# A change to a kernel

A Trainium2 kernel in raw Bass. Each change is traced through the code before it is run; then its result is given, and at the end why.

## The inputs

From the reference program:

~~~python
D_MODEL = 1024
BATCH = 1
SEQ = 128
DEPTH = 2
DEC_BATCH = 1
DEC_SEQ = 256
PAST_LEN = 128
GRID_W = 64
N_EVEN = (DEPTH + 1) // 2
N_ODD = DEPTH // 2
EPS = 1e-6
Q_BLOCK = 128
ROPE_THETA = 10000.0
SSD_HEADS = 16
SSD_HEADDIM = 64
SSD_INNER = SSD_HEADS * SSD_HEADDIM
SSD_GROUPS = 2
SSD_STATE = 64
SSD_CONV = 3
SSD_CHUNK = 128
SSD_CONV_DIM = SSD_INNER + 2 * SSD_GROUPS * SSD_STATE
MLA_HEADS = 8
MLA_Q_LORA = 256
MLA_KV_LORA = 128
MLA_NOPE = 64
MLA_ROPE = 32
MLA_V = 64
MLA_QK = MLA_NOPE + MLA_ROPE
EVEN_SPLITS = (SSD_INNER,
               SSD_INNER + SSD_CONV_DIM,
               SSD_INNER + SSD_CONV_DIM + SSD_HEADS,
               SSD_INNER + SSD_CONV_DIM + SSD_HEADS + MLA_Q_LORA)
E_IN = EVEN_SPLITS[-1] + MLA_KV_LORA + MLA_ROPE
E_OUT = SSD_INNER + MLA_HEADS * MLA_V
GQA_HEADS = 16
GQA_KV_HEADS = 4
GQA_HEAD_DIM = 64
ODD_SPLITS = (GQA_HEADS * GQA_HEAD_DIM, (GQA_HEADS + GQA_KV_HEADS) * GQA_HEAD_DIM)
O_OUT = GQA_HEADS * GQA_HEAD_DIM
TOP_K = 2
~~~

The reference program's inputs, by name, type and shape:

~~~text
x_prompt: float32 [1, 128, 1024]
x_sample: float32 [1, 256, 1024]
c: float32 [1, 1024]
state_ssd_fwd: float32 [1, 1, 16, 64, 64]
state_ssd_bwd: float32 [1, 1, 16, 64, 64]
cache_mla_ckv: float32 [1, 1, 128, 128]
cache_mla_kpe: float32 [1, 1, 128, 32]
cache_gqa_k: float32 [1, 1, 128, 4, 64]
cache_gqa_v: float32 [1, 1, 128, 4, 64]
c_ctx: float32 [1024]
g_mix: float32 [2, 1024]
g_ffn: float32 [2, 1024]
w_ada: float32 [2, 1024, 6144]
b_ada: float32 [2, 6144]
w_router: float32 [1024, 16]
router_bias: float32 [16]
w_exp_gate: float32 [2, 16, 1024, 256]
w_exp_up: float32 [2, 16, 1024, 256]
w_exp_down: float32 [2, 16, 256, 1024]
w_in_even: float32 [1, 1024, 2736]
ssd_conv_w: float32 [1, 3, 1280]
ssd_conv_b: float32 [1, 1280]
ssd_a_log_fwd: float32 [1, 16]
ssd_a_log_bwd: float32 [1, 16]
ssd_dt_bias_fwd: float32 [1, 16]
ssd_dt_bias_bwd: float32 [1, 16]
ssd_d: float32 [1, 16]
ssd_norm: float32 [1, 1024]
mla_q_a_norm: float32 [1, 256]
mla_w_q_b: float32 [1, 256, 768]
mla_kv_a_norm: float32 [1, 128]
mla_w_kv_b: float32 [1, 128, 1024]
mla_q_norm: float32 [1, 96]
mla_k_norm: float32 [1, 96]
w_out_even: float32 [1, 1536, 1024]
w_in_odd: float32 [1, 1024, 1536]
gqa_q_norm: float32 [1, 64]
gqa_k_norm: float32 [1, 64]
w_out_odd: float32 [1, 1024, 1024]
~~~

## The kernel

This version passes the check below. Parts that the changes do not touch are left out, as marked.

~~~python
from contextlib import ExitStack
import numpy as np
import concourse.bass as bass
from concourse import mybir
P = 128
D = 1024
DC = D // P
T = 384
NT = T // P
DEPTH = 2
EPS = 1e-6
HS, PS, NS = 16, 64, 64
HG = HS // 2
# ... lines 14 to 16 left out
NE, NG, GS, FE = 16, 4, 4, 256
GRID_W = 64
THETA = 10000.0
CONV_C = 10
SLOT = 3072
RING = 8
N_ADA, N_INE, N_OUTE, N_MOE, N_INO, N_OUTO = 16, 7, 4, 32, 4, 3
# ... lines 24 to 31 stand in the diff
S_MOE1 = S_OUTO + N_OUTO
N_SLOTS = S_MOE1 + N_MOE
BIG = 1e30
SMALL = [("ident", P), ("ones", P), ("cond", 2 * DC), ("g_mix", DEPTH * DC), ("b_ada", DEPTH * 48), ("tri_f", P), ("tri_b", P), ("mask_f", P), ("mask_b", P),
         ("cos_e", 2 * ROPE), ("sin_e", 2 * ROPE), ("cos_o", 2 * HD), ("sin_o", 2 * HD),
# ... lines 37 to 43 stand in the diff
for _n, _w in SMALL:
    OFF[_n] = (_at, _w)
    _at += _w
N_SMALL = _at
N_SMALL_FIRST = OFF["tri_f"][0]
def build(nc, small_d, x_d, w_d, y_d, stf_d, stb_d, ckv_d, kpe_d, gk_d, gv_d):
# ... lines 50 to 53 left out
    MUL, ADD, MAX, MIN, EQ = ALU.mult, ALU.add, ALU.max, ALU.min, ALU.is_equal
    ctx = ExitStack()
    with ctx:
        sb = lambda name, n: ctx.enter_context(nc.sbuf_tensor(name, [P, n], f32))
        sem = lambda name: ctx.enter_context(nc.semaphore(name))
        ring = ctx.enter_context(nc.sbuf_tensor("ring", [P, RING, SLOT], f32))
        xT = ctx.enter_context(nc.sbuf_tensor("xT", [P, DC, T], f32))
        hTt = sb("hT", DC * T)
# ... lines 62 to 67 left out
        def sm(name):
            o, w = OFF[name]
            return small[:, o:o + w]
        ident, ones = sm("ident"), sm("ones")
        tri = [sm("tri_f"), sm("tri_b")]
        mask = [sm("mask_f"), sm("mask_b")]
# ... lines 74 to 80 left out
        mod = [misc[:, 0:96], misc[:, 96:192]]
        condS = misc[:, 192:208]
        AB = misc[:, 208:240]
        ssd_r = misc[:, 240:241]
        zs, xc, oTy, oTm, lat, dk, e_sm = region(0, 3072, CONV_C * 385, 3072, 1536, 1152, 144, 1000)
        TAIL = 3072 + CONV_C * 385 + 3072 + 1536 + 1152 + 144 + 1000
# ... lines 87 to 92 stand in the diff
        oTm3 = oTm.rearrange("p (c t) -> p c t", c=4)
        latT = lat.rearrange("p (c t) -> p c t", c=3)
        dk3 = dk.rearrange("p (t n) -> p t n", t=NT)
        e96 = [e_sm[:, 96 * i:96 * i + 96] for i in range(10)]
        xdt = [hTt[:, 0:1024], hTt[:, 1024:2048]]
        xtok = hTt[:, 2048:3072]
# ... lines 99 to 102 left out
        h0 = [sm("h0")[:, 0:512], sm("h0")[:, 512:1024]]
# ... lines 104 to 111 left out
        m_att = region(3072 + CONV_C * 385 + 3072 + 1536, 4 * 384, 2 * 896, 24, 24)
# ... lines 113 to 124 left out
        htok, xg, xgT, S_sb, sel, yacc, sil, act_b, actT, rt = region(
            0, NT * D, D, NT * D, NT * T, NT * P, NT * D, 512, 512, 512, 1100)
# ... lines 127 to 131 left out
        rtT = sel[0:NE, 0:T]
        rt3 = [rt[:, 720 + 3 * i:720 + 3 * i + 3] for i in range(8)]
        gates = rt48[11]
        gates_g, pos_g = rt[:, 840:900], rt[:, 900:915]
        gslot = rt[:, 776:776 + NT * GS]
        gcur = rt[:, 824:824 + NT * GS]
        sil_of, act_of, actT_of = ([x[:, 0:256], x[:, 256:512], xg[:, 256 * i:256 * i + 256]] for i, x in enumerate((sil, act_b, actT)))
# ... lines 139 to 145 stand in the diff
            ytok_ready ysq_ready ynorm_ready ynormed yT_ready cache_keys gsq_ready ssd_done lsq_ready lr_ready latn_ready
            qt_copied qk_sq qk_r qk_ready kt_nope qkT_ready
            max_ready e_ready p_ready pt_ready pv_done o_ready x_new row_done row_copied
            qkv_ready rt_exp flags_ready
            group_found gcur_ready next_group""".split()
        S = {n: sem(n) for n in names}
        slot_full = [sem(f"slot_full{i}") for i in range(RING)]
# ... lines 153 to 172 left out
        for l in range(DEPTH):
            job(("ss", l, 0), "A")
            if l == 0:
                job(("dk",), "D")
                for c in range(CONV_C):
                    job(("xbc", c), "A")
                for c in range(3):
                    job(("lat", c), "D")
# ... lines 181 to 183 left out
                job(("cum",), "D")
# ... lines 185 to 232 left out
        RB = 5
        index = {n: i for i, (n, _) in enumerate(jobs)}
        assert len(index) == len(jobs)
        emptied, _cnt = [], {"A": 0, "D": 0}
        for n, by in jobs:
            _cnt[by] += 1
# ... lines 239 to 253 stand in the diff
        KEYS = [(0, 128), (128, 384), (128, 384)]
        XC0 = [0, 129, 257]
        TILE = [slice(P * t, P * t + P) for t in range(NT)]
        SEG = [slice(0, P), slice(P, T)]
        def by_size(engine, g, group):
            more = engine.value_load(flags[0:1, bass.ds(g * 2, 1)], min_val=0, max_val=1)
# ... lines 260 to 270 left out
        def _(sp):
            def load(n, at, wait):
                if wait is not None:
                    sp.wait_ge(S["slot_used"], wait)
                sp.dma_start(ring[:, at, :], w_d[bass.ds(n, 1), :, :].rearrange("a p n -> p (a n)")).then_inc(slot_full[at], 16)
            for n in range(RING):
                load(n, n, None)
                if n == 2:
                    sp.dma_start(xT[:, :, :], x_d).then_inc(S["in_x"], 16)
                if n == N_FIRST - 1:
                    sp.dma_start(small[:, N_SMALL_FIRST:], small_d[:, N_SMALL_FIRST:]).then_inc(S["in_small"], 16)
            with sp.Fori(1, N_SLOTS // RING) as i:
                for j in range(RING):
                    load(i * RING + j, j, i * RING + (j - RING + 1))
            for n in range(N_SLOTS // RING * RING, N_SLOTS):
                load(n, n % RING, n - RING + 1)
# ... lines 287 to 291 left out
        def _(pe):
# ... lines 293 to 301 left out
            def filled(ins):
                ins.then_inc(S["job_done"], 1)
            def slot(n):
                pe.wait_ge(slot_full[n % RING], 16 * (n // RING + 1))
                return ring[:, n % RING, :]
            def used(ins):
                ins.then_inc(S["slot_used"], 1)
            mm = pe.matmul
            def ada(n):
                if n == 0:
                    pe.wait_ge(S["cond_ready"], 1)
# ... lines 313 to 326 stand in the diff
                if n + 1 in PARTS:
                    turn_row(n)
                    pe.drain().then_inc(S["ada_done"], 1)
            def turn_row(n):
                pe.wait_ge(S["row_copied"], n + 1)
                for m in range(3):
                    c = 384 + 2 * (3 * (n % N_ADA) + m)
                    pe.transpose(ps[:, 7, c:c + 2], mod_row[0 if n >= N_FIRST else n % 2][:, P * m:P * m + P], ident[0:2, 0:2])
            def late_ada(*point):
                for n in LATE.get(point if len(point) > 1 else point[0], []):
                    ada(n)
            def sum_squares(l, i):
                b = fill("ss", l, i)
                if i:
                    pe.wait_ge(S["sq_sum"], (DC - 1) * (l + 1))
                    filled(mm(b[:, 0:T], ones, sq_acc, start=True, stop=True))
                    return
                for k in range(DC):
                    pe.wait_ge(S["sq_ready"], 2 * DC * l + k + 1)
                    ins = mm(b[:, 0:T], ones, hT[:, k, :], start=(k == 0), stop=(k == DC - 1))
                filled(ins)
            def h_chunk(l, i, k):
                pe.wait_ge(S["h_ready"], DC * (2 * l + i) + k + 1)
            def project(name, out, lhs, rhs, n=DC):
                for k in range(n):
                    ins = mm(out, lhs(k), rhs(k), start=(k == 0), stop=(k == n - 1))
                return ins
            def attention(kind, heads, q_of, k_of, v_of, places):
# ... lines 355 to 357 left out
                for u in range(NT * heads + AHEAD):
                    if u < NT * heads:
# ... lines 360 to 362 left out
                        filled(mm(b[:, 0:nk], q_of(t, h), k_of(h, k0, nk), start=True, stop=True))
# ... lines 364 to 374 left out
            def values(kind, h, base, pairs, v_of, PTb):
# ... lines 376 to 381 left out
                mm(ps[r, 5 + pair % 2, 0:P], v_of(0, h), pt[:, 0:P], start=True, stop=True)
                for k in range(NT):
                    ins = mm(ps[r, 5 + pair % 2, P:T], v_of(1 + k, h), pt[:, P + 256 * k:P + 256 * k + 256], start=(k == 0), stop=(k == NT - 1))
                ins.then_inc(S["pv_done"], 1)
            def project_out(l, n_k, cols, first, src):
                pe.wait_ge(S["o_ready"], HM // 2 + (HQ // 2 if l else 0))
                for j, n in enumerate(cols):
# ... lines 389 to 393 left out
                    pe.drain().then_inc(S["slot_used"], 1)
            def moe(l):
# ... lines 396 to 422 left out
                pe.wait_ge(S["mod_ready"], len(PARTS))
                pe.wait_ge(S["flags_ready"], l + 1)
                first = S_MOE1 if l else S_MOE0
                with pe.Fori(0, NG) as g:
                    def wait(b, step, n):
                        per = PER_GROUP[step]
                        pe.wait_ge(BLOCK[b][step], g * per + (per * NG * l + n))
                    def gather(b):
                        if b:
                            wait(b, "sel_ready", 1)
                        else:
                            pe.wait_ge(BLOCK[0]["sel_ready"], g + ((NG + 1) * l + 1))
# ... lines 435 to 441 left out
                        pe.wait_ge(S["gcur_ready"], g + ((NG + 1) * l + 1))
# ... lines 443 to 470 left out
                    def down(e, b):
                        a2 = (first + 2 * e + 1) % RING
                        at_, bank_y = (2, 6) if b else (e % 2, 4)
                        wait(b, "trc_ready", e + 1)
                        for h in range(2):
                            if e:
                                wait(b, "acc_ready", 2 * e - 1 + h)
                            for j in range(2):
                                ins = mm(ps[:, bank_y + h, :], actT_of[at_][:, P * j:P * j + P],
                                         ring[:, a2, 1024 + 1024 * j + 512 * h:1024 + 1024 * j + 512 * h + 512], start=(j == 0), stop=(j == 1))
# ... lines 481 to 486 left out
                    def scatter(b):
                        for c in range(DC):
# ... lines 489 to 492 left out
                            mm(ps[:, SC_BANK[c % 4], 0:T], yacc3[:, b, P * c:P * c + P], S_sb[:, T * b:T * b + T],
                               start=True, stop=True).then_inc(BLOCK[b]["sc_done"], 1)
                        wait(b, "sc_used", DC)
                    def group(beyond):
                        gather(0)
                        beyond(gather)
                        for e in range(GS):
                            for a in (first + 2 * e, first + 2 * e + 1):
                                pe.wait_ge(slot_full[a % RING], g * 16 + 16 * (a // RING + 1))
# ... lines 502 to 512 left out
            pe.wait_ge(S["in_first"], 16)
            for n in range(N_FIRST):
                if n == N_FIRST - 1:
                    sum_squares(0, 0)
                ada(n)
            pe.wait_ge(S["in_small"], 16)
            wdk = sm("w_dk").rearrange("p (k n) -> p k n", k=DC)
            b = fill("dk")
            for t in range(NT):
                for k in range(DC):
                    if t == 0:
                        h_chunk(0, 0, k)
# ... lines 525 to 531 stand in the diff
                        b = fill("xbc", c) if c < CONV_C else fill("lat", c - CONV_C)
                        filled(project("in", b[:, 0:T], lambda k: w[:, k, P * m:P * m + P], lambda k: hT[:, k, :]))
                if s >= 4:
                    lo = P if s == 4 else 0
                    for t in range(NT):
# ... lines 537 to 542 stand in the diff
            for d in range(2):
                ins = mm(b[:, 48 * d:48 * d + 48], tri[d], e96[3][:, 48 * d:48 * d + 48], start=True, stop=True)
            filled(ins)
            b = fill("tot")
            filled(mm(b[:, 0:96], ones, e96[3], start=True, stop=True))
            pe.wait_ge(S["lsq_ready"], 1)
            b = fill("sl", 0)
            for k in range(2):
                ins = mm(b[:, 0:T], ones, lsq[:, T * k:T * k + T], start=(k == 0), stop=(k == 1))
            filled(ins)
            b = fill("sl", 1)
            filled(mm(b[:, 0:T], ones, lsq[:, 2 * T:3 * T], start=True, stop=True))
            late_ada("cum")
            pe.wait_ge(S["xc_ready"], CONV_C)
            nfull = 0
            for i, (t, full) in enumerate(STEPS):
                c0 = XC0[t]
                for k in range(2):
                    b = fill("xt", i, k)
                    for c in range(4):
                        ins = pe.transpose(b[:, P * c:P * c + P], xc3[:, 4 * k + c, c0:c0 + P], ident)
                    filled(ins)
                b = fill("bt", i)
                filled(pe.transpose(b[:, 0:P], xc3[:, 8, c0:c0 + P], ident))
                if i == 0:
                    late_ada("state")
                if full:
                    for g in range(2):
                        b = fill("g", i, g)
                        filled(mm(b[:, 0:P], xc3[64 * g:64 * g + 64, 8, c0:c0 + P], xc3[64 * g:64 * g + 64, 9, c0:c0 + P], start=True, stop=True))
                    base = 8 * nfull
                    def cums(u):
                        q, d = u // 2, u % 2
                        b = fill("bc", i, u)
                        for h in range(4):
                            col = 48 * d + HS * t + 4 * q + h
                            ins = mm(b[:, P * h:P * h + P], e96[3][:, col:col + 1].broadcast_to([P, P]), tri[d], start=True, stop=True)
                        filled(ins)
                    def diag(u):
                        q, d = u // 2, u % 2
                        pe.wait_ge(S["s_ready"], base + u + 1)
                        for h in range(4):
                            hh = 4 * (q % 2) + h
                            ins = mm(ps[:, 5 + q // 2, 64 * hh:64 * hh + 64], dec[u % 3][:, P * h:P * h + P],
# ... lines 587 to 591 left out
                    late_ada("unit", i, -1)
                    for u in range(8):
# ... lines 594 to 596 left out
                        late_ada("unit", i, u)
# ... lines 598 to 653 left out
            for i in range(NT + 1):
                for s in range(N_INO):
                    if i < NT:
# ... lines 657 to 664 left out
                        if i == NT - 1:
                            pe.drain().then_inc(S["slot_used"], 1)
# ... lines 667 to 684 left out
        def _(act):
            n_chain, n_taken = [0], [0]
            mine = [j for j, (_, by) in enumerate(jobs) if by == "A"]
            def link(ins):
                n_chain[0] += 1
                ins.then_inc(S["chain_act"], 1)
                act.wait_ge(S["chain_act"], n_chain[0])
            def take(*name):
                j = mine[n_taken[0]]
                assert jobs[j][0] == name, (jobs[j], name)
                act.wait_ge(S["job_done"], j + 1)
                n_taken[0] += 1
                return bank(j)
            def emptied_by(ins):
                ins.then_inc(S["free_act"], 1)
            def after(name):
                act.wait_ge(S["job_done"], index[name] + 1)
# ... lines 702 to 704 left out
            act.dma_start(small[:, 0:N_SMALL_FIRST], small_d[:, 0:N_SMALL_FIRST]).then_inc(S["in_first"], 16)
            act.wait_ge(S["in_first"], 16)
            A(condS, sm("cond"), ACT.Silu).then_inc(S["cond_ready"], 1)
# ... lines 708 to 710 left out
            def root_mean_square(l, i):
                for c in range(DC):
                    if l == 0 and i == 0:
                        act.wait_ge(S["in_x"], 16)
                    else:
                        act.wait_ge(S["x_new"], DC * (2 * l + i - 1) + c + 1)
                    A(hT[:, c, :], xT[:, c, :], ACT.Square).then_inc(S["sq_ready"], 1)
                b = take("ss", l, i)
                root(rn, b[:, 0:T], D).then_inc(S["r_ready"], 1)
                act.wait_ge(S["r_ready"], 2 * l + i + 1)
                act.sem_inc(S["free_act"], 1)
            def shift(l, i):
                sh = mod[l][:, 16 * 3 * i:16 * (3 * i + 1)]
                for c in range(DC):
# ... lines 725 to 727 left out
                    ins.then_inc(S["h_ready"], 1)
            def attention(kind, heads, places):
# ... lines 730 to 733 left out
                for u in range(NT * heads + AHEAD):
                    if u < NT * heads:
# ... lines 736 to 743 left out
                        act.sem_inc(S["free_act"], 1)
                    v = u - AHEAD
                    if v >= 0:
                        h, t = v // NT, v % NT
                        b = take(kind, "pT", v)
# ... lines 749 to 757 left out
                        act.sem_inc(S["free_act"], 1)
# ... lines 759 to 761 left out
            def moe(l):
                norm(l, 1)
                b = take("rt", l)
                A(rtT, b[0:NE, 0:T], ACT.Exp, scale=-1.0).then_inc(S["rt_exp"], 1)
                act.wait_ge(S["rt_exp"], l + 1)
                act.sem_inc(S["free_act"], 1)
                for n in ("gk", "gv") if l else ():
                    act.wait_ge(outs[n], 16)
                for j in range(2 * NT):
                    b = take("htok", l, j)
                    emptied_by(act.copy(htok3[:, j // 2, 512 * (j % 2):512 * (j % 2) + 512], b[:, :]))
                act.wait_ge(S["flags_ready"], l + 1)
                with act.Fori(0, NG) as g:
                    def wait(b, step, n):
                        per = PER_GROUP[step]
                        act.wait_ge(BLOCK[b][step], g * per + (per * NG * l + n))
                    def gather(b):
# ... lines 779 to 781 left out
                        act.copy(S_sb[:, T * b:T * b + T], ps[:, 7, 0:T])
# ... lines 783 to 797 left out
                            if e:
                                turned_act(e - 1, 0)
                            silu(e, 0)
                            beyond(lambda b: both(e, b))
                        turned_act(GS - 1, 0)
                    by_size(act, g, group)
            def copy_row(n):
                late = n >= N_FIRST
                act.wait_ge(S["row_done"], n + 1)
                act.sem_inc(S["slot_used"], 1)
                act.copy(mod_row[0 if late else n % 2], ps[0:2, 7 if late else 5 + n % 2, 0:384]).then_inc(S["row_copied"], 1)
            def late_rows(*point):
                for n in LATE.get(point if len(point) > 1 else point[0], []):
                    copy_row(n)
            for n in range(N_FIRST):
                if n == N_FIRST - 1:
                    root_mean_square(0, 0)
                copy_row(n)
            shift(0, 0)
            act.wait_ge(S["in_small"], 16)
            convb = sm("conv_b")
            def conv_silu(c):
                act.wait_ge(S["xc_raw"], c + 1)
                A(xc3[:, c, :], xc3[:, c, :], ACT.Silu, bias=convb[:, c:c + 1]).then_inc(S["xc_ready"], 1)
            for c in range(CONV_C):
                b = take("xbc", c)
                if c >= 2:
                    act.wait_ge(S["xc_raw"], c - 1)
                else:
                    act.wait_ge(S["xr_used"], 1)
                act.copy(xr[c % 2][:, 1:129], b[:, 0:P])
                act.copy(xr[c % 2][:, 130:386], b[:, P:T]).then_inc(S["xr_ready"], 1)
                act.wait_ge(S["xr_ready"], c + 1)
# ... lines 831 to 843 stand in the diff
            A(e96[1], e96[1], ACT.Ln, bias=1.0).then_inc(S["e_mid"], 1)
            late_rows("dt")
            for k, n in ((0, 2 * P), (1, P)):
                b = take("sl", k)
                root(lr[k], b[:, 0:T], n).then_inc(S["lr_ready"], 1)
                act.wait_ge(S["lr_ready"], k + 1)
                act.sem_inc(S["free_act"], 1)
# ... lines 851 to 854 left out
            late_rows("cum")
            nfull = 0
            ssdn = sm("ssd_norm")
            for i, (t, full) in enumerate(STEPS):
                if i:
                    act.wait_ge(S["xtok_used"], i)
                for k in range(2):
                    b = take("xt", i, k)
                    emptied_by(act.copy(xtok[:, 512 * k:512 * k + 512], b[:, :]))
                b = take("bt", i)
                emptied_by(act.copy(Btok, b[:, 0:P]))
                act.wait_ge(S["free_act"], emptied[index[("bt", i)]][1])
                act.sem_inc(S["xtok_ready"], 1)
                if i == 0:
                    late_rows("state")
                if full:
                    for g in range(2):
                        b = take("g", i, g)
                        emptied_by(act.copy(Gs2[g], b[:, 0:P]))
                    act.wait_ge(S["free_act"], emptied[index[("g", i, 1)]][1])
                    act.sem_inc(S["g_ready"], 1)
                    for u in range(8):
                        act.wait_ge(S["seg_ready"], 8 * nfull + u + 1)
                        A(dec[u % 3], dec[u % 3], ACT.Exp).then_inc(S["dec_ready"], 1)
                        if u:
                            late_rows("unit", i, u - 2)
                    late_rows("unit", i, 6)
                    late_rows("unit", i, 7)
                    for n in LATE[("tail", i)][:1]:
# ... lines 884 to 887 left out
                    for n in LATE[("tail", i)][1:]:
                        copy_row(n)
                    for k in range(2):
                        b = take("yT", i, k)
                        for c in range(4):
                            ins = A(oTy3[:, 4 * k + c, TILE[t]], b[:, P * c:P * c + P], ACT.Copy, scale=ssdn[:, 4 * k + c:4 * k + c + 1])
                        emptied_by(ins)
                    late_rows("end", i)
                    nfull += 1
            by_head = lambda ap, n: ap.rearrange("p (h n) -> p h n", h=n)
            for k in range(N_PREP + 1):
                if k < N_PREP:
# ... lines 900 to 912 left out
                    act.sem_inc(S["qt_copied"], 1)
# ... lines 914 to 917 left out
                if k:
                    for hh in range(2):
# ... lines 920 to 924 left out
                        act.sem_inc(S["free_act"], 1)
# ... lines 926 to 930 left out
            def turn_gqa(out, *name):
# ... lines 932 to 935 left out
                act.sem_inc(S["free_act"], 1)
            for i in range(NT + 1):
                if i < NT:
                    t = ORDER[i]
                    for s in (1, 3):
# ... lines 941 to 943 left out
                        act.sem_inc(S["free_act"], 1)
# ... lines 945 to 958 left out
        def _(dve):
            n_chain, n_taken = [0], [0]
            mine = [j for j, (_, by) in enumerate(jobs) if by == "D"]
            def link(ins):
                n_chain[0] += 1
                ins.then_inc(S["chain_dve"], 1)
                dve.wait_ge(S["chain_dve"], n_chain[0])
            def take(*name):
                j = mine[n_taken[0]]
                assert jobs[j][0] == name, (jobs[j], name)
                dve.wait_ge(S["job_done"], j + 1)
                n_taken[0] += 1
                return bank(j)
            def emptied_by(ins):
                ins.then_inc(S["free_dve"], 1)
            def after(*name):
                dve.wait_ge(S["job_done"], index[name] + 1)
            tt, ts, stt = dve.tensor_tensor, dve.tensor_scalar, dve.scalar_tensor_tensor
# ... lines 977 to 982 left out
            def modulation(part):
                lo, hi = ([0] + PARTS)[part], PARTS[part]
                l, lo, hi = lo // N_ADA, 3 * (lo % N_ADA), 3 * ((hi - 1) % N_ADA + 1)
                dve.wait_ge(S["ada_done"], part + 1)
                tt(mod[l][:, 2 * lo:2 * hi].rearrange("p (c n) -> p c n", n=2), ps[:, 7, 384 + 2 * lo:384 + 2 * hi].rearrange("p (c n) -> p c n", n=2),
                   spread(sm("b_ada")[:, 48 * l + lo:48 * l + hi], 2), ADD).then_inc(S["mod_ready"], 1)
                dve.wait_ge(S["mod_ready"], part + 1)
            def normaliser(l, i):
                dve.wait_ge(S["r_ready"], 2 * l + i + 1)
# ... lines 992 to 1003 left out
            def residual(l, part, name):
                gt = mod[l][:, 16 * part:16 * part + 16]
                for c in range(DC):
# ... lines 1007 to 1011 left out
                    dve.sem_inc(S["free_dve"], 1)
# ... lines 1013 to 1023 left out
            def sum_heads(ss, sq):
                dve.tensor_reduce(ss, sq, AX.X, ADD).then_inc(S["qk_sq"], 1)
# ... lines 1026 to 1032 left out
            def attention(kind, heads, places, out):
# ... lines 1034 to 1039 left out
                for u in range(n_u + 1):
# ... lines 1041 to 1044 left out
                    if v >= 0:
# ... lines 1046 to 1049 left out
                        ts(p, p, rs[:, v:v + 1], None, MUL).then_inc(S["p_ready"], 1)
# ... lines 1051 to 1055 left out
            def pair_out(k, pairs, base, out):
                dve.wait_ge(S["pv_done"], base // NT + 2 * k + 2)
                dve.tensor_copy(out[:, k, :], ps[:, 5 + (pairs + k) % 2, 0:T]).then_inc(S["o_ready"], 1)
            def gates_of(l):
# ... lines 1060 to 1063 left out
                ts(s, b[:, 0:48], 1.0, None, ADD).then_inc(S["free_dve"], 1)
# ... lines 1065 to 1080 left out
                dve.sem_inc(S["group_found"], 1)
# ... lines 1082 to 1093 left out
                dve.sem_inc(S["free_dve"], 1)
                dve.sem_inc(S["flags_ready"], 1)
# ... lines 1096 to 1114 left out
            def moe(l):
# ... lines 1116 to 1120 left out
                with dve.Fori(0, NG) as g:
                    def wait(b, step, n):
                        per = PER_GROUP[step]
                        dve.wait_ge(BLOCK[b][step], g * per + (per * NG * l + n))
# ... lines 1125 to 1133 left out
                    def product(e, b):
                        wait(b, "sil_ready", e + 1)
                        at_, bank_ = (2, 3) if b else (e % 2, e % 2)
                        stt(act_of[at_], ps[:, bank_, 256:512], gslot[:, GS * b + e:GS * b + e + 1],
                            sil_of[at_], MUL, MUL).then_inc(BLOCK[b]["act_ready"], 1)
                    def add(e, b):
                        for h in range(2):
                            wait(b, "dn_done", 2 * e + h + 1)
                            if h and b == 0:
                                dve.sem_inc(S["slot_used"], 2)
                            y, part = yacc3[:, b, 512 * h:512 * h + 512], ps[:, (6 if b else 4) + h, :]
                            ins = tt(y, y, part, ADD) if e else dve.tensor_copy(y, part)
# ... lines 1146 to 1149 left out
                    def scatter(b):
                        for c in range(DC):
                            wait(b, "sc_done", c + 1)
                            for q in range(2):
                                ins = stt(xT[:, c, SEG[q]], ps[:, SC_BANK[c % 4], SEG[q]], gt[:, 2 * c + q:2 * c + q + 1], xT[:, c, SEG[q]], MUL, ADD)
                            ins.then_inc(BLOCK[b]["sc_used"], 1)
                    def group(beyond):
# ... lines 1157 to 1165 left out
                        dve.wait_ge(S["next_group"], g + (NG * l + 1))
# ... lines 1167 to 1171 left out
                for b in range(NT):
                    dve.wait_ge(BLOCK[b]["sc_used"], DC * NG * (l + 1))
                dve.sem_inc(S["x_new"], DC)
            dve.wait_ge(S["in_first"], 16)
            dve.wait_ge(S["in_x"], 16)
# ... lines 1177 to 1179 left out
            dve.wait_ge(S["in_small"], 16)
            dve.wait_ge(S["h_scaled"], DC)
            for i in range(2):
                for c in (0, 129, 386):
                    link(dve.memset(xr[i][:, c:c + 1], 0.0))
            dve.sem_inc(S["xr_used"], 1)
            b = take("dk")
            emptied_by(dve.tensor_copy(dk, b[:, 0:144]))
# ... lines 1188 to 1202 stand in the diff
                link(tt(by_tile(e96[0], d), dk3[:, :, 0:HS], over(sm("dt_bias")[:, HS * d:HS * d + HS], NT), ADD))
            link(ts(e96[1], e96[0], -1.0, None, MUL))
            tt(e96[1], e96[0], e96[1], MIN).then_inc(S["e_in"], 1)
            dve.wait_ge(S["e_mid"], 1)
            link(stt(e96[2], e96[0], 0.0, e96[1], MAX, ADD))
            for d in range(2):
                link(stt(by_tile(e96[3], d), by_tile(e96[2], d), -1.0, over(e96[6][:, HS * d:HS * d + HS], NT), MUL, MUL))
            dve.sem_inc(S["dt_ready"], 1)
            after("z", 2, NT - 1)
            tt(lsq, lat, lat, MUL).then_inc(S["lsq_ready"], 1)
            b = take("cum")
            emptied_by(ts(e96[4], b[:, 0:96], -1.0, None, MUL))
            dve.wait_ge(S["free_dve"], emptied[index[("cum",)]][1])
            b = take("tot")
            link(tt(e96[9], b[:, 0:96], e96[4], ADD))
            emptied_by(dve.tensor_copy(e96[6], b[:, 0:96]))
            dve.wait_ge(S["free_dve"], emptied[index[("tot",)]][1])
            dve.sem_inc(S["cum_copied"], 1)
            dve.wait_ge(S["e_cum"], 1)
            link(tt(e96[7], e96[2], e96[9], MUL))
            dve.wait_ge(S["lr_ready"], 2)
            link(dve.reciprocal(lr_both, lr_both))
            for c in range(3):
                g = sm("q_a_norm")[:, c:c + 1] if c < 2 else sm("kv_a_norm")
                ins = stt(latT[:, c, :], latT[:, c, :], g, lr[c // 2], MUL, MUL)
            ins.then_inc(S["latn_ready"], 1)
# ... lines 1229 to 1235 stand in the diff
                    base = 8 * nfull
                    for d in range(2):
                        link(tt(cut(xdt[d], HS), cut(xtok, HS), spread(e96[2][:, col(d)], PS), MUL))
                    def segment(u):
                        q, d = u // 2, u % 2
                        b = take("bc", i, u)
                        if u >= 3:
                            dve.wait_ge(S["diag_done"], base + u - 2)
                        for h in range(4):
                            c = 48 * d + HS * t + 4 * q + h
                            ins = stt(dec[u % 3][:, P * h:P * h + P], b[:, P * h:P * h + P], e96[4][:, c:c + 1], mask[d], ADD, ADD)
                        ins.then_inc(S["seg_ready"], 1)
                        dve.wait_ge(S["seg_ready"], base + u + 1)
                        dve.sem_inc(S["free_dve"], 1)
                    def scores(u):
# ... lines 1251 to 1254 left out
                        tt(cut(dec[u % 3], 4), cut(dec[u % 3], 4), over(Gs2[q // 2], 4), MUL).then_inc(S["s_ready"], 1)
# ... lines 1256 to 1262 left out
                    link(tt(cut(ytok, HS), cut(xtok, HS), spread(sm("d_skip"), PS), MUL))
                    link(tt(ytok, ytok, ps[:, 5:7, :].rearrange("p a n -> p (a n)"), ADD))
                    if t:
                        for d in range(2):
                            for g in range(2):
                                b = take("off", i, d, g)
                                link(tt(cut(ytmp, 8), cut(b[:, 0:512], 8), spread(e96[5][:, 48 * d + HS * t + 8 * g:48 * d + HS * t + 8 * g + 8], PS), MUL))
                                dve.sem_inc(S["free_dve"], 1)
                                link(tt(ytok[:, 512 * g:512 * g + 512], ytok[:, 512 * g:512 * g + 512], ytmp, ADD))
                    dve.wait_ge(S["z_ready"], 3 * NT)
                    tt(ytok, ytok, zs3[:, t, :], MUL).then_inc(S["ysq_ready"], 1)
                    dve.wait_ge(S["ynorm_ready"], nfull + 1)
                    link(dve.reciprocal(ssd_r, ssd_r))
                    ts(ytok, ytok, ssd_r[:, 0:1], None, MUL).then_inc(S["ynormed"], 1)
                    after("yT", i, 1)
                    nfull += 1
                for d in STATES[i]:
                    link(tt(cut(xw, HS), cut(xtok, HS), spread(e96[7][:, col(d)], PS), MUL))
                    dve.sem_inc(S["xw_ready"], 1)
                    b = take("st", i, d)
                    for g in range(2):
# ... lines 1284 to 1287 left out
                        else:
                            cd = e96[8][r, 48 * d + HS * t + 8 * g:48 * d + HS * t + 8 * g + 8]
                            link(tt(cut(dst[r, :], 8), cut(h0[d][r, :], 8), spread(cd, PS), MUL))
                            ins = tt(dst[r, :], dst[r, :], b[r, :], ADD)
                        link(ins)
                    dve.sem_inc(S["free_dve"], 1)
                    dve.sem_inc(S["st_done"], 1)
                dve.sem_inc(S["xtok_used"], 1)
            rot = lambda n, t, w: sm(n)[:, w * (t - 1):w * t]
            for k in range(N_PREP + 1):
# ... lines 1298 to 1307 left out
                if k:
# ... lines 1309 to 1314 left out
                    dve.sem_inc(S["qk_ready"], 1)
# ... lines 1316 to 1322 left out
            dve.sem_inc(S["xr_used"], 1)
# ... lines 1324 to 1327 left out
            double(gkt[3], sm("k_cache")).then_inc(S["cache_keys"], 1)
            for i, t in enumerate(ORDER):
                for s in (0, 2):
                    b = take("in", s, t)
                    emptied_by(dve.tensor_copy(qkv3[:, t, 384 * s:384 * s + 384], b[:, 0:384]))
# ... lines 1333 to 1337 left out
                link(tt(gsq[NT + t], k, k, MUL))
                sum_heads(gss[NT + t], cut(gsq[NT + t], HKV))
                for j, (x, nh, g, v) in enumerate(((q, HQ, "gq_norm", t), (k, HKV, "gk_norm", NT + t))):
                    qk_norm(N_PREP + 2 * i + j, cut(x, nh), nh, HD, sm(g), gss[v], cut(gsq[v], nh),
# ... lines 1342 to 1346 left out
                    dve.sem_inc(S["qk_ready"], 1)
# ... lines 1348 to 1351 left out
        def _(pool):
            def sum_chunks(l):
                for c in range(1, DC):
                    pool.wait_ge(S["sq_ready"], DC * (2 * l + 1) + c + 1)
                    if c > 1:
                        pool.wait_ge(S["sq_sum"], (DC - 1) * l + c - 1)
                    pool.tensor_tensor(sq_acc, hT[:, 0, :] if c == 1 else sq_acc, hT[:, c, :], ADD).then_inc(S["sq_sum"], 1)
            def even_out(l):
                pool.wait_ge(S["flags_ready"], l + 1)
                with pool.Fori(0, NG) as g:
                    pool.wait_ge(BLOCK[0]["xg0_done"], g + (NG * l + 1))
                    for b in (1, 2):
# ... lines 1364 to 1366 left out
                        with pool.Else():
                            for n in steps:
                                pool.sem_inc(BLOCK[b][n], PER_GROUP[n])
            pool.wait_ge(S["dk_copied"], 1)
            pool.dma_start(kpe_d, dk3[:, 0, HS:48]).then_inc(outs["kpe"], 16)
# ... lines 1372 to 1375 left out
            pool.dma_start(ckv_d, latT[:, 2, 0:P]).then_inc(outs["ckv"], 16)
# ... lines 1377 to 1380 left out
            pool.dma_start(gv_d, qkv3[:, 0, 1280:1536]).then_inc(outs["gv"], 16)
            sum_chunks(1)
            even_out(1)
def _constants():
    f = np.float32
    j, i = np.arange(P)[:, None], np.arange(P)[None, :]
# ... lines 1387 to 1392 stand in the diff
    for name, n in (("e", ROPE), ("o", HD)):
        half = n // 4
        inv = np.power(f(THETA), -np.arange(half, dtype=f) / f(half)).astype(f)
        cos, sin = [], []
        for pos in (tok // GRID_W, tok % GRID_W):
            ang = pos.astype(f)[:, None] * inv[None, :]
            cos += [np.cos(ang)] * 2
            sin += [-np.sin(ang), np.sin(ang)]
        for kind, parts in (("cos_", cos), ("sin_", sin)):
            a = np.concatenate(parts, axis=1).astype(f)
            c[kind + name] = a.reshape(2, P, n).transpose(1, 0, 2).reshape(P, 2 * n)
    return c
def _chunks(v):
    v = np.asarray(v)
    return np.ascontiguousarray(v.reshape(-1, P).T)
def _rows(v):
    return np.tile(np.asarray(v).reshape(1, -1), (P, 1))
def _kxn(w, cols):
    k, n = w.shape
    a = w.reshape(k // P, P, n // cols, cols).transpose(2, 1, 0, 3)
    return a.reshape(n // cols, P, -1)
def kernel(**inputs):
    import concourse.bacc as bacc
    from concourse.bass_utils import run_bass_kernel_spmd
    a = {k: np.asarray(v) for k, v in inputs.items()}
    w_in = a["w_in_even"][0]
    z, xbc, dt, ql, kv = np.split(w_in, (1024, 2304, 2320, 2576), axis=1)
    c = _constants()
    state = lambda s: s[0, 0].reshape(2, HG, PS, NS).transpose(0, 3, 1, 2).reshape(P, HG * PS)
    c.update(g_mix=_chunks(a["g_mix"]), g_ffn=_chunks(a["g_ffn"]), b_ada=_chunks(a["b_ada"]),
             conv_w=_chunks(a["ssd_conv_w"]), conv_b=_chunks(a["ssd_conv_b"]), ssd_norm=_chunks(a["ssd_norm"]),
             q_a_norm=_chunks(a["mla_q_a_norm"]), kv_a_norm=_chunks(a["mla_kv_a_norm"]),
             cond=np.stack([a["c_ctx"].reshape(DC, P), a["c"].reshape(DC, P)], axis=-1).transpose(1, 0, 2).reshape(P, 2 * DC),
             q_norm=_rows(a["mla_q_norm"]), k_norm=_rows(a["mla_k_norm"]), gq_norm=_rows(a["gqa_q_norm"]), gk_norm=_rows(a["gqa_k_norm"]),
             router_bias=_rows(a["router_bias"]),
             a_log=_rows(np.concatenate([a["ssd_a_log_fwd"][0], a["ssd_a_log_bwd"][0]])),
             dt_bias=_rows(np.concatenate([a["ssd_dt_bias_fwd"][0], a["ssd_dt_bias_bwd"][0]])),
             d_skip=_rows(a["ssd_d"]), ckv_cache=a["cache_mla_ckv"][0, 0].T, kpe_cache=a["cache_mla_kpe"][0, 0],
             k_cache=a["cache_gqa_k"][0, 0].reshape(P, -1), v_cache=a["cache_gqa_v"][0, 0].reshape(P, -1),
             h0=np.concatenate([state(a["state_ssd_fwd"]), state(a["state_ssd_bwd"])], axis=1),
             w_router=_kxn(a["w_router"], NE)[0], w_dk=_kxn(np.concatenate([dt, kv[:, P:]], axis=1), 48)[0],
             w_q_b=_kxn(a["mla_w_q_b"][0], 768)[0], w_kv_b=a["mla_w_kv_b"][0])
    small = np.concatenate([c[n].reshape(P, w) for n, w in SMALL], axis=1)
# ... lines 1436 to 1443 stand in the diff
    slots[S_OUTO:S_OUTO + 2] = _kxn(wo[:, :768], 384)
    slots[S_OUTO + 2, :, :2048] = _kxn(wo[:, 768:], 256)[0]
    for l, at in ((0, S_MOE0), (1, S_MOE1)):
        gu = np.concatenate([a["w_exp_gate"][l], a["w_exp_up"][l]], axis=2).reshape(NE, DC, P, 2 * FE).transpose(0, 2, 1, 3).reshape(NE, P, -1)
        dn = a["w_exp_down"][l].reshape(NE, 2, P, D).transpose(0, 2, 1, 3).reshape(NE, P, -1)
        slots[at:at + N_MOE] = np.concatenate([gu, dn], axis=2).reshape(NE, P, 2, SLOT).transpose(0, 2, 1, 3).reshape(N_MOE, P, SLOT)
    x = np.concatenate([a["x_prompt"][0], a["x_sample"][0]], axis=0)
    xt = np.ascontiguousarray(x.reshape(T, DC, P).transpose(2, 1, 0))
    nc = bacc.Bacc("TRN2", target_bir_lowering=False, num_devices=1)
    arrays = {"small_in": np.ascontiguousarray(small), "x_in": xt, "w_in": slots}
    ins = [nc.dram_tensor(n, v.shape, mybir.dt.from_np(v.dtype), kind="ExternalInput").ap() for n, v in arrays.items()]
    shapes = {"y_out": (P, DC, T), "stf_out": (P, HG * PS), "stb_out": (P, HG * PS), "ckv_out": (P, P), "kpe_out": (P, ROPE),
# ... lines 1456 to 1459 left out
    y = np.asarray(r["y_out"]).transpose(2, 1, 0).reshape(T, D)
    unstate = lambda s: np.ascontiguousarray(np.asarray(s).reshape(2, NS, HG, PS).transpose(0, 2, 3, 1).reshape(1, 1, HS, PS, NS))
    return (np.ascontiguousarray(y[:P])[None], np.ascontiguousarray(y[P:])[None], unstate(r["stf_out"]), unstate(r["stb_out"]),
            np.ascontiguousarray(np.asarray(r["ckv_out"]).T)[None, None], np.asarray(r["kpe_out"])[None, None],
            np.asarray(r["gk_out"]).reshape(1, 1, P, HKV, HD), np.asarray(r["gv_out"]).reshape(1, 1, P, HKV, HD))
~~~

## The check

Each version is built for the chip and then run in the instruction-level simulator with its race detector on. The run must end, and the outputs must be finite and agree with the reference within bounds. A version can fail by a data race, a semaphore race, a deadlock, NaN or inf, wrong values, a read of memory that it has not written, or a refusal by the build. The simulator fills memory that was never written with NaN and refuses most reads of bytes that still belong to an earlier tile.

## Change 1, to the kernel above

~~~diff
--- before.py
+++ after.py
@@ -24,8 +24,8 @@
 S_ADA0 = 0
 N_FIRST = 6
 S_INE = S_ADA0 + N_FIRST
-S_ADA_LATE = S_INE + N_INE
-S_OUTE = S_ADA_LATE + 2 * N_ADA - N_FIRST
+S_ADA_LATE = S_INE + 2 * N_INE
+S_OUTE = S_ADA_LATE + 2 * N_ADA - N_FIRST - N_INE
 S_MOE0 = S_OUTE + N_OUTE
 S_INO = S_MOE0 + N_MOE
 S_OUTO = S_INO + N_INO
@@ -37,7 +37,7 @@
          ("g_ffn", DEPTH * DC), ("conv_w", 3 * CONV_C), ("conv_b", CONV_C),
          ("ssd_norm", DC), ("q_a_norm", 2), ("kv_a_norm", 1),
          ("q_norm", QM), ("k_norm", QM), ("gq_norm", HD), ("gk_norm", HD), ("router_bias", NE),
-         ("a_log", 2 * HS), ("dt_bias", 2 * HS), ("d_skip", HS), ("first_wins", NG + NE),
+         ("a_log", 2 * HS), ("dt_bias", 2 * HS), ("d_skip", HS), ("first_wins", NG + NE), ("unit_rows", 4),
          ("slots", P), ("ckv_cache", P), ("kpe_cache", ROPE), ("k_cache", HKV * HD), ("v_cache", HKV * HD), ("h0", 2 * HG * PS),
          ("w_router", DC * NE), ("w_dk", DC * 48), ("w_q_b", 2 * HM * QM), ("w_kv_b", HM * (NOPE + VM))]
 OFF, _at = {}, 0
@@ -87,6 +87,7 @@
         rn, _, sq_acc = region(TAIL, 384, 116, 384)
         mod_row = [U[0:2, TAIL + 896:TAIL + 1280], U[0:2, TAIL + 500:TAIL + 884]]
         xr = [region(TAIL + 387 * i, 387)[0] for i in range(2)]
+        ada_acc = [oTy[:, 384 * i:384 * i + 384] for i in range(2)]
         zs3 = zs.rearrange("p (t n) -> p t n", t=NT)
         xc3 = xc.rearrange("p (c t) -> p c t", c=CONV_C)
         oTy3 = oTy.rearrange("p (c t) -> p c t", c=8)
@@ -139,7 +140,7 @@
         pcol = rt[:, 804:807]
         flags_f = rt[:, 808:816]
         flags = rt[:, 816:824].bitcast(mybir.dt.int32)
-        names = """in_first in_small in_x cond_ready ada_done mod_ready sq_ready ss_used r_ready h_ready ab_ready slot_used job_done
+        names = """in_first ada_by_dve ada_chunk in_small in_x cond_ready ada_done mod_ready sq_ready ss_used r_ready h_ready ab_ready slot_used job_done
             free_act free_dve chain_dve chain_act sq_sum h_scaled xr_ready xr_used xc_raw xc_ready z_ready lat_copied
             dk_copied e_in e_mid dt_ready cum_copied e_cum
             xtok_ready xtok_used xdt_ready g_ready seg_ready dec_ready s_ready diag_done xw_ready st_done
@@ -239,15 +240,16 @@
             emptied.append((by, _cnt[by]))
         free_of = {"A": S["free_act"], "D": S["free_dve"]}
         bank = lambda j: ps[:, j % RB, :]
-        POINTS = [("dt", 1), ("cum", 1), ("state", 2)]
-        for _i in (1, 2, 3):
-            POINTS += [(("unit", _i, _u), 1) for _u in ((-1, 2, 5) if _i == 1 else (-1,))] + [(("tail", _i), 2), (("end", _i), 1)]
+        POINTS = [(("in", _s), 1) for _s in range(N_INE)] + [("dt", 1), ("cum", 1), ("state", 1)]
+        POINTS += [(("unit", 1, -1), 1), (("tail", 1), 1), (("end", 1), 1), (("unit", 2, -1), 1), (("tail", 2), 1), (("unit", 3, -1), 1), (("tail", 3), 2)]
         POINTS += [(("mla", _k), 1) for _k in range(N_PREP + 1)]
         LATE = {}
         for _p, _n in POINTS:
             _done = sum(len(x) for x in LATE.values())
             LATE[_p] = list(range(N_FIRST + _done, N_FIRST + _done + _n))
         assert sum(len(x) for x in LATE.values()) == 2 * N_ADA - N_FIRST
+        BY_DVE = range(N_FIRST, N_FIRST + N_INE)
+        ada_slot = lambda n: S_ADA0 + n if n < N_FIRST else S_INE + 1 + 2 * (n - N_FIRST) if n in BY_DVE else S_ADA_LATE + n - N_FIRST - N_INE
         PARTS = [N_FIRST, N_ADA, 2 * N_ADA]
         SC_BANK = [6, 7, 4, 5]
         KSLOT = [0, 2, 3, 1]
@@ -313,14 +315,19 @@
                 if n in PARTS:
                     pe.wait_ge(S["mod_ready"], PARTS.index(n) + 1)
                 late = n >= N_FIRST
-                w = slot(S_ADA_LATE + n - N_FIRST if late else S_ADA0 + n).rearrange("p (k n) -> p k n", k=DC)
                 row = ps[0:2, 7 if late else 5 + n % 2, 0:384]
                 if late and n not in PARTS:
                     turn_row(n - 1)
                 elif n >= 2 and not late:
                     pe.wait_ge(S["row_copied"], n - 1)
-                for k in range(DC):
-                    ins = mm(row, condS[:, 2 * k:2 * k + 2], w[:, k, :], start=(k == 0), stop=(k == DC - 1))
+                if n in BY_DVE:
+                    pe.wait_ge(S["ada_by_dve"], n - N_FIRST + 1)
+                    for c in range(2):
+                        ins = mm(row, sm("unit_rows")[:, 2 * c:2 * c + 2], ada_acc[c], start=(c == 0), stop=(c == 1))
+                else:
+                    w = slot(ada_slot(n)).rearrange("p (k n) -> p k n", k=DC)
+                    for k in range(DC):
+                        ins = mm(row, condS[:, 2 * k:2 * k + 2], w[:, k, :], start=(k == 0), stop=(k == DC - 1))
                 ins.then_inc(S["row_done"], 1)
                 if not late and n:
                     turn_row(n - 1)
@@ -525,7 +532,7 @@
                     ins = mm(b[:, 48 * t:48 * t + 48], hT[:, k, TILE[t]], wdk[:, k, :], start=(k == 0), stop=(k == DC - 1))
             filled(ins)
             for s in range(N_INE):
-                w = slot(S_INE + s).rearrange("p (k n) -> p k n", k=DC)
+                w = slot(S_INE + 2 * s).rearrange("p (k n) -> p k n", k=DC)
                 for m in range(3):
                     c = 3 * s + m
                     if c < 13:
@@ -537,6 +544,7 @@
                         b = fill("z", s - 4, t)
                         filled(project("z", b[:, 0:T - lo], lambda k: hT[:, k, TILE[t]], lambda k: w[:, k, lo:T]))
                 pe.drain().then_inc(S["slot_used"], 1)
+                late_ada("in", s)
             late_ada("dt")
             pe.wait_ge(S["dt_ready"], 1)
             b = fill("cum")
@@ -831,13 +839,17 @@
                 act.sem_inc(S["free_act"], 1)
                 if c:
                     conv_silu(c - 1)
+                if c % 3 == 2:
+                    late_rows("in", c // 3)
             conv_silu(CONV_C - 1)
+            late_rows("in", 3)
             for i, (lo, w) in enumerate([(0, 256), (256, 384), (640, 384)]):
                 for t in range(NT):
                     b = take("z", i, t)
                     A(zs3[:, t, lo:lo + w], b[:, 0:w], ACT.Silu).then_inc(S["z_ready"], 1)
                     act.wait_ge(S["z_ready"], 3 * i + t + 1)
                     act.sem_inc(S["free_act"], 1)
+                late_rows("in", 4 + i)
             act.wait_ge(S["e_in"], 1)
             A(e96[6][:, 0:32], sm("a_log"), ACT.Exp)
             link(A(e96[1], e96[1], ACT.Exp))
@@ -1188,15 +1200,37 @@
             dve.wait_ge(S["free_dve"], 1)
             dve.sem_inc(S["dk_copied"], 1)
             cw = sm("conv_w")
-            for c in range(CONV_C):
-                dve.wait_ge(S["xr_ready"], c + 1)
-                r, o = xr[c % 2], xc3[:, c, :]
-                link(ts(o, r[:, 1:386], cw[:, CONV_C + c:CONV_C + c + 1], None, MUL))
-                link(stt(o, r[:, 0:385], cw[:, c:c + 1], o, MUL, ADD))
-                stt(o, r[:, 2:387], cw[:, 2 * CONV_C + c:2 * CONV_C + c + 1], o, MUL, ADD).then_inc(S["xc_raw"], 1)
-            for c in range(3):
-                b = take("lat", c)
-                emptied_by(dve.tensor_copy(latT[:, c, :], b[:, 0:T]))
+            def ada_products(n):
+                if n > BY_DVE[0]:
+                    dve.wait_ge(S["row_done"], n)
+                dve.wait_ge(slot_full[ada_slot(n) % RING], 16 * (ada_slot(n) // RING + 1))
+                w = ring[:, ada_slot(n) % RING, :].rearrange("p (k n) -> p k n", k=DC)
+                for k in range(DC):
+                    for c in range(2):
+                        x = condS[:, 2 * k + c:2 * k + c + 1]
+                        if k:
+                            dve.wait_ge(S["ada_chunk"], chunks[0] - 1)
+                            ins = stt(ada_acc[c], w[:, k, :], x, ada_acc[c], MUL, ADD)
+                        else:
+                            ins = ts(ada_acc[c], w[:, k, :], x, None, MUL)
+                        chunks[0] += 1
+                        ins.then_inc(S["ada_chunk"], 1)
+                dve.wait_ge(S["ada_chunk"], chunks[0])
+                dve.sem_inc(S["ada_by_dve"], 1)
+            chunks = [0]
+            dve.wait_ge(S["cond_ready"], 1)
+            for s in range(N_INE):
+                for c in range(3 * s, min(3 * s + 3, CONV_C)):
+                    dve.wait_ge(S["xr_ready"], c + 1)
+                    r, o = xr[c % 2], xc3[:, c, :]
+                    link(ts(o, r[:, 1:386], cw[:, CONV_C + c:CONV_C + c + 1], None, MUL))
+                    link(stt(o, r[:, 0:385], cw[:, c:c + 1], o, MUL, ADD))
+                    stt(o, r[:, 2:387], cw[:, 2 * CONV_C + c:2 * CONV_C + c + 1], o, MUL, ADD).then_inc(S["xc_raw"], 1)
+                for c in range(3 * s, 3 * s + 3):
+                    if CONV_C <= c < CONV_C + 3:
+                        b = take("lat", c - CONV_C)
+                        emptied_by(dve.tensor_copy(latT[:, c - CONV_C, :], b[:, 0:T]))
+                ada_products(BY_DVE[s])
             def by_tile(ap, d):
                 return ap[:, 48 * d:48 * d + 48].rearrange("p (t n) -> p t n", t=NT)
             for d in range(2):
@@ -1229,7 +1263,7 @@
             nfull = 0
             for i, (t, full) in enumerate(STEPS):
                 dve.wait_ge(S["xtok_ready"], i + 1)
-                if i == 2:
+                if i == 1:
                     modulation(1)
                 col = lambda d: slice(48 * d + HS * t, 48 * d + HS * t + HS)
                 if full:
@@ -1387,6 +1421,7 @@
     c = {"ident": (i == j).astype(f), "ones": np.ones((P, P), f),
          "tri_f": (j <= i).astype(f), "tri_b": (j >= i).astype(f),
          "mask_f": np.where(j <= i, f(0), f(-BIG)), "mask_b": np.where(j >= i, f(0), f(-BIG)),
+         "unit_rows": np.tile(np.array([1, 0, 0, 1], f), (P, 1)),
          "slots": np.tile(np.arange(1, P + 1).astype(f), (P, 1)),
          "first_wins": np.tile(np.concatenate([np.arange(NG, 0, -1), np.arange(NE, 0, -1)]).astype(f), (P, 1))}
     tok = np.arange(2 * P)
@@ -1436,8 +1471,9 @@
     slots = np.zeros((N_SLOTS, P, SLOT), w_in.dtype)
     ada = [_kxn(a["w_ada"][l], 384) for l in range(DEPTH)]
     slots[S_ADA0:S_ADA0 + N_FIRST] = ada[0][:N_FIRST]
-    slots[S_ADA_LATE:S_OUTE] = np.concatenate([ada[0][N_FIRST:], ada[1]])
-    slots[S_INE:S_INE + N_INE] = _kxn(np.concatenate([xbc, ql, kv[:, :P], z], axis=1), 384)
+    slots[S_INE + 1:S_INE + 2 * N_INE:2] = ada[0][N_FIRST:N_FIRST + N_INE]
+    slots[S_ADA_LATE:S_OUTE] = np.concatenate([ada[0][N_FIRST + N_INE:], ada[1]])
+    slots[S_INE:S_INE + 2 * N_INE:2] = _kxn(np.concatenate([xbc, ql, kv[:, :P], z], axis=1), 384)
     slots[S_OUTE:S_OUTE + N_OUTE] = _kxn(a["w_out_even"][0], 256)
     slots[S_INO:S_INO + N_INO] = _kxn(a["w_in_odd"][0], 384)
     wo = a["w_out_odd"][0]
~~~

### Trace

1. Hunks in order.
 - Slot map: `S_ADA_LATE = S_INE + 2 * N_INE`, and `S_OUTE` shortened by `N_INE`. Touches the ring order.
 - `unit_rows`, 4 columns, joins `SMALL`.
 - `ada_acc` is two 384-wide views of `oTy`.
 - Semaphores `ada_by_dve` and `ada_chunk` are new.
 - `POINTS`, `BY_DVE`, `ada_slot` reschedule the late rows.
 - PE `ada` gets a branch for rows 6 to 12; bank 7.
 - PE `in` loop reads `S_INE + 2 * s` and calls `late_ada("in", s)` after the drain on `slot_used`.
 - ACT calls `late_rows("in", ...)` among convolution and z work.
 - DVE gets `ada_products` between convolutions.
 - `modulation(1)` moves from step 2 to step 1.
 - The host fills `unit_rows` and the interleaved slots.

2. Slot map. `S_INE` = 6, `S_ADA_LATE` = 6+14 = 20, `S_OUTE` = 20+32-6-7 = 39; formerly 13+26 = 39. `ada_slot(6)` = 7, `ada_slot(9)` = 13, `ada_slot(12)` = 19, `ada_slot(13)` = 20, `ada_slot(31)` = 38. The host writes `S_INE+1 : S_INE+14 : 2` = 7, 9, ..., 19, seven entries, and even slots 6, ..., 18. Host and device agree.

3. Row counts. New `POINTS`: 7 + 1+1+1, then unit/tail/end of 1 three, unit/tail of 2 two, unit 3 one, tail 3 two: 18. The old list gave 4 + 6 + 4 + 4 = 18. The assertion holds. Missing keys such as `("end", 2)` go through `LATE.get(..., [])`; ACT indexes only `LATE[("tail", i)]`, which exists for 1, 2, 3. PE's tail lines are left out.

4. Arithmetic. `ada_acc[c]` collects `w[:, k, :]` times `condS[:, 2*k+c]` over 8 k. With `unit_rows` = [1,0,0,1], c=0 has stationary columns [1,0] and c=1 has [0,1], so output row c is the partition sum of `ada_acc[c]`. That equals the old eight-matmul sum. `sm("unit_rows")` lies after `tri_f`, in the part PE waits for with `in_small`. The [P,1] SBUF scalar is legal on the Vector engine. Growth is 16 bytes per partition in `small`.

5. Same-engine dependencies on DVE. The Trainium skill's VectorE page says a read after a write on that engine needs a semaphore. For k=1, c=0, `chunks[0]` = 2 and the wait is for 1: the k=0, c=0 write is complete. For k=1, c=1 the wait is for 2. For k=7, c=1, `chunks[0]` = 15 and the wait is for 14, the k=6, c=1 instruction. The final wait for 16 precedes `ada_by_dve`. For the next row, `dve.wait_ge(S["row_done"], n)` with n=7 means row 6's matmul has finished reading `ada_acc`. Is `oTy` in use by another writer then? The printed writer is the yT copy in STEPS, whose PE job follows `late_ada("in", 6)`. Closed on the printed lines.

6. Deadlock question, s=0. PE fills xbc 0, 1, 2, drains, then waits for `ada_by_dve` 1. DVE needs `xr_ready` 3, which ACT gives at c=2 before its own `late_rows("in", 0)`. Slot 7 is among the first eight loads. Row 6 also needs `mod_ready` 1. Row done, ACT copies. Middle, s=3: DVE convolves c=9, takes lat 0 and 1, makes row 9; ACT reaches `late_rows("in", 3)` after `conv_silu(9)`. s=4: ACT takes three z tiles, then row 10; DVE takes lat 2, then row 10. s=6 ends with row 12, for which PE's `turn_row(11)` needs ACT's copy after z group 1. No cycle.

7. Part 1 of the modulation. Row 15 is at `"state"` in i=0, `turn_row(15)` then raises `ada_done` to 2. DVE's `modulation(1)` at i=1 needs only that. Row 16 at `("unit", 1, -1)` waits for `mod_ready` 2. The move matches.

8. Bank 7 and `mod_row[0]`. Each late row waits for `turn_row(n-1)`, hence `row_copied` n. `mod_row[0]` spans TAIL+896 to TAIL+1280; `xr` ends at TAIL+774. They do not overlap.

9. The ring's release count. SP's load n waits for `slot_used` ≥ n-7, a bare count. It is raised by ACT, `act.sem_inc(S["slot_used"], 1)` in `copy_row`, and by PE, `pe.drain().then_inc(S["slot_used"], 1)` in the `in` loop. Formerly all seven drains came before row 6, and row 6's increment followed its matmul, so the two engines' increments stood in one order. Now they alternate. Are they still ordered?
 After s=0 the count is 6+1 = 7. PE issues `ada(6)`, raising `row_done` to 7, and goes directly to s=1. ACT, on `row_done` 7, raises `slot_used`. PE drains s=1 and raises it too.

10. What could hold PE's s=1 drain behind ACT's row-6 increment? `turn_row(6)`, with `row_copied` 7, comes only inside `ada(7)`, after that drain. The fills in s=1 are xbc 3, 4, 5, jobs 5, 6, 7; with `RB = 5` they need the banks of jobs 0, 1, 2 (ss, dk, xbc 0). ACT's row-6 increment comes after it has released xbc 2, job 4. `slot(8)` needs only load 8, which waits for a count of 1. Nothing printed orders the two.
 So load 15, waiting for 8, can be met by ACT's row-6 increment or by PE's s=1 drain. The same recurs at s=2 with row 7: fills need jobs 3, 4, 5, while ACT's row 7 follows xbc 5, job 7.

11. Does the ambiguity corrupt data? Load 15 overwrites ring place 7, whose reader was DVE in row 6. PE had waited for `ada_by_dve` 1 before s=1, so even its drain implies that read is finished. Count 9 needs both increments, since row 7 lies behind s=1's drain. Bytes are safe; in likely timing ACT increments soon after `row_done`, well before 24 more matmuls. The fault is the wait itself: two unordered increments from two engines can satisfy one threshold.

12. Weighing. Values, slots, the DVE chain and progress all close. The remaining fault is on `slot_used`: rows 6 onward from ACT against the s=1 onward drains from PE, with SP's wait for 8 the first that either can meet. The separate `free_act` and `free_dve` show the passing code keeping the two engines' counts apart for the banks. The forecast is a semaphore race report; a pass remains possible if the detector judges only the order actually simulated or the byte accesses.

Verdict before the run: it fails with a semaphore race (chance of passing: 35 in 100).

### Result

The version failed with a semaphore race.

~~~text
SemaphoreRace: PE (I-354) increments semaphore 113:slot_used from 8 to 9 and is not ordered after SP (I-8411)'s wait for it >= 8, which can be met by Activation (I-3746) (incremented it to 8) and also by this update: on hardware the wait may pass after either.
~~~

## Trying a fix

Steps 9 and 10 found this fault. Activation's I-3746 is row 6's `sem_inc`, the eighth increment; PE's I-354 is the drain of s=1, the ninth. SP's wait for 8 is load 15's. This repair orders every `in` drain after the preceding row's increment; waiting for `row_copied` there does so.

~~~diff
--- before.py
+++ after.py
@@ -544,4 +544,5 @@
                         b = fill("z", s - 4, t)
                         filled(project("z", b[:, 0:T - lo], lambda k: hT[:, k, TILE[t]], lambda k: w[:, k, lo:T]))
+                pe.wait_ge(S["row_copied"], N_FIRST + s)
                 pe.drain().then_inc(S["slot_used"], 1)
                 late_ada("in", s)
~~~

`copy_row` raises `slot_used` before the copy that raises `row_copied`, so the s=1 drain follows row 6's increment, and so on to s=6; row s+6 already follows its drain. At s=0 the count 6 is already reached. The wait adds no cycle: ACT reaches row s+5 using only tiles that PE filled by step s-1. The left-out tail lines and aliases of `oTy` remain the risk of a hidden second fault. Chance of passing: 83 in 100.

The patched version passed the check.

The run confirms that ordering the `in` drains behind `row_copied` clears the report and ends with correct outputs; the patched version was not run on a chip. The patch cures the fault and keeps the interleaving. From s=1 to s=6 it gives up only a release of the weight slot ahead of ACT's copy: `turn_row` in the `late_ada("in", s)` that follows already made PE wait for the same count.

## Why change 1 failed

The rule, which the message states in part: an increment that could meet a wait for at least a count in place of one that it counted must be ordered after that wait or after the increments it counted. Before the change PE's drains in the `in` loop all preceded row 6, and `row_done` put ACT's increment behind them. On the printed lines only the checker objects, since the bytes are safe; the chip was not run.

The trace in hindsight. Steps 9 and 10 decided it, and they hold. Step 11's finding that the bytes are safe follows from the code and was not tested by a run. The result settles step 12's doubt: the check judges which increments can meet the wait, not only the simulated order or the byte accesses. Step 3 left PE's tail lines open and step 5 rested on printed writers of `oTy`; neither bears on this fault, and the patched version passed with both unchanged.

To carry over. When a change interleaves work so that two engines raise one counted semaphore in alternation, check for each threshold that every increment that could meet the wait in place of one that it counts is ordered after the wait, or after the increments that it counts, even where the bytes are safe under either.
